# Stick-breaking attention phase: reordered weight chunks, PSUM bank assignment and overlap of the last two head pairs across the tensor, scalar and vector engines

A Trainium2 kernel in raw Bass, reviewed for correctness before it was run.

## The reference

~~~python
import math
import jax, jax.numpy as jnp
from jax import lax
import numpy as np
D_MODEL = 2048
BATCH = 1
SEQ = 256
DEPTH = 1
CHUNK = 64
SB_HEADS = 8
SB_HEAD_DIM = 128
SB_WIDTH = SB_HEADS * SB_HEAD_DIM
SB_QBLOCK = 128
HG_HEADS = 8
HG_KEY_DIM = 128
HG_VAL_DIM = 128
HG_WIDTH = HG_HEADS * HG_KEY_DIM
HG_VWIDTH = HG_HEADS * HG_VAL_DIM
RMS_EPS = 1e-6
PEER_HEADS = 8
PEER_HALF = 128
PEER_QDIM = 2 * PEER_HALF
N_KEYS = 128
N_EXPERTS = N_KEYS * N_KEYS
PEER_TOPK = 16
PEER_TOKBLOCK = 128
DEEPNORM_ALPHA = (2.0 * DEPTH) ** 0.25
DEEPNORM_BETA = (8.0 * DEPTH) ** -0.25
LN_EPS = 1e-5
IN_SIZES = (SB_WIDTH, SB_WIDTH, SB_WIDTH,
            HG_WIDTH, HG_WIDTH, HG_VWIDTH, HG_VWIDTH,
            D_MODEL, D_MODEL)
IN_OFFSETS = tuple(int(v) for v in np.cumsum(IN_SIZES)[:-1])
D_IN = int(sum(IN_SIZES))
kernel_name = "hybrid_sb_hgrn2_peer_deepnorm_block"
def layer_norm(x, g, b):
    xf = x.astype(jnp.float32)
    mu = jnp.mean(xf, axis=-1, keepdims=True)
    var = jnp.mean(jnp.square(xf - mu), axis=-1, keepdims=True)
    y = (xf - mu) * lax.rsqrt(var + LN_EPS) * g.astype(jnp.float32) + b.astype(jnp.float32)
    return y.astype(x.dtype)
def split_heads(t, n_heads):
    bsz, seq, _ = t.shape
    return t.reshape(bsz, seq, n_heads, -1).transpose(0, 2, 1, 3)
def merge_heads(t):
    bsz, nh, seq, d = t.shape
    return t.transpose(0, 2, 1, 3).reshape(bsz, seq, nh * d)
def stick_breaking_attention(q, k, v):
    seq = q.shape[2]
    scale = 1.0 / math.sqrt(q.shape[-1])
    outs = []
    for blk in range(seq // SB_QBLOCK):
        start = blk * SB_QBLOCK
        end = start + SB_QBLOCK
        z = jnp.einsum('bhqd,bhkd->bhqk', q[:, :, start:end], k[:, :, :end]) * scale
        t_pos = start + jnp.arange(SB_QBLOCK)
        s_pos = jnp.arange(end)
        mask = s_pos[None, :] < t_pos[:, None]
        log_1mb = jnp.where(mask, jax.nn.log_sigmoid(-z), 0.0)
        tail = lax.cumsum(log_1mb, axis=3, reverse=True) - log_1mb
        w = jnp.where(mask, jnp.exp(jax.nn.log_sigmoid(z) + tail), 0.0)
        outs.append(jnp.einsum('bhqk,bhkd->bhqd', w, v[:, :, :end]))
    return jnp.concatenate(outs, axis=2)
def hgrn2_chunk_scan(q, k, log_f, v):
    bsz, nh, seq, dk = q.shape
    dv = v.shape[-1]
    nc = seq // CHUNK
    def to_chunks(t):
        return t.reshape(bsz, nh, nc, CHUNK, t.shape[-1]).transpose(2, 0, 1, 3, 4)
    causal = jnp.tril(jnp.ones((CHUNK, CHUNK), dtype=bool))
    def step(state, inp):
        qc, kc, lfc, vc = inp
        b = jnp.cumsum(lfc, axis=2)
        diff = b[:, :, :, None, :] - b[:, :, None, :, :]
        decay = jnp.exp(jnp.where(causal[:, :, None], diff, -jnp.inf))
        scores = jnp.einsum('bhtd,bhsd,bhtsd->bhts', qc, kc, decay)
        o = (jnp.einsum('bhts,bhse->bhte', scores, vc)
             + jnp.einsum('bhtd,bhde->bhte', qc * jnp.exp(b), state))
        b_last = b[:, :, -1:, :]
        new_state = (jnp.exp(b_last[:, :, 0, :])[..., None] * state
                     + jnp.einsum('bhsd,bhse->bhde', kc * jnp.exp(b_last - b), vc))
        return new_state, o
    init = jnp.zeros((bsz, nh, dk, dv), jnp.float32)
    _, o = lax.scan(step, init, (to_chunks(q), to_chunks(k), to_chunks(log_f), to_chunks(v)))
    return o.transpose(1, 2, 0, 3, 4).reshape(bsz, nh, seq, dv)
def hybrid_mixer(h, w_in, lower_bound, hg_norm_g, w_branch_a, w_branch_b, w_out):
    f32 = jnp.float32
    proj = h @ w_in
    sb_q, sb_k, sb_v, hg_q, hg_f, hg_i, hg_g, gate_a, gate_b = jnp.split(proj, IN_OFFSETS, axis=-1)
    a_out = stick_breaking_attention(split_heads(sb_q, SB_HEADS).astype(f32),
                                     split_heads(sb_k, SB_HEADS).astype(f32),
                                     split_heads(sb_v, SB_HEADS).astype(f32))
    a_out = merge_heads(a_out).astype(h.dtype)
    lb = lower_bound.astype(f32).reshape(HG_HEADS, 1, HG_KEY_DIM)
    fgate = lb + (1.0 - lb) * jax.nn.sigmoid(split_heads(hg_f, HG_HEADS).astype(f32))
    o = hgrn2_chunk_scan(split_heads(hg_q, HG_HEADS).astype(f32), 1.0 - fgate, jnp.log(fgate),
                         split_heads(hg_i, HG_HEADS).astype(f32))
    o = o * lax.rsqrt(jnp.mean(jnp.square(o), axis=-1, keepdims=True) + RMS_EPS)
    b_out = (merge_heads(o) * hg_norm_g.astype(f32)
             * jax.nn.silu(hg_g.astype(f32))).astype(h.dtype)
    merged = jax.nn.sigmoid(gate_a) * (a_out @ w_branch_a) + jax.nn.sigmoid(gate_b) * (b_out @ w_branch_b)
    return merged @ w_out
def peer_ffn(h, w_q, sub_keys, u_tab, v_tab):
    bsz, seq, d = h.shape
    n_tok = bsz * seq
    hf = h.reshape(n_tok, d)
    q = (hf @ w_q).reshape(n_tok, PEER_HEADS, 2, PEER_HALF).astype(jnp.float32)
    half_scores = jnp.einsum('thpd,hpnd->thpn', q, sub_keys.astype(jnp.float32))
    s_top, i_top = lax.top_k(half_scores, PEER_TOPK)
    cand = (s_top[:, :, 0, :, None] + s_top[:, :, 1, None, :]).reshape(n_tok, PEER_HEADS, -1)
    cand_idx = (i_top[:, :, 0, :, None] * N_KEYS + i_top[:, :, 1, None, :]).reshape(n_tok, PEER_HEADS, -1)
    best, pos = lax.top_k(cand, PEER_TOPK)
    expert_idx = jnp.take_along_axis(cand_idx, pos, axis=-1)
    gates = jax.nn.softmax(best, axis=-1).astype(h.dtype)
    n_blk = n_tok // PEER_TOKBLOCK
    def block(args):
        xb, ib, gb = args
        act = jnp.einsum('td,thkd->thk', xb, u_tab[ib])
        w = gb * jax.nn.gelu(act, approximate=False)
        return jnp.einsum('thk,thkd->td', w, v_tab[ib])
    out = lax.map(block, (hf.reshape(n_blk, PEER_TOKBLOCK, d),
                          expert_idx.reshape(n_blk, PEER_TOKBLOCK, PEER_HEADS, PEER_TOPK),
                          gates.reshape(n_blk, PEER_TOKBLOCK, PEER_HEADS, PEER_TOPK)))
    return out.reshape(bsz, seq, d)
def setup_inputs(seed: int = 0) -> dict:
    key = jax.random.key(seed)
    ks = jax.random.split(key, 20)
    def nrm(k, shape, scale):
        return jax.random.normal(k, shape, jnp.float32) * scale
    L = DEPTH
    return {
        "x": nrm(ks[0], (BATCH, SEQ, D_MODEL), 1.0),
        "c": nrm(ks[1], (BATCH, D_MODEL), 1.0),
        "w_ada": nrm(ks[2], (L, D_MODEL, 6 * D_MODEL), 0.5 * D_MODEL ** -0.5),
        "b_ada": nrm(ks[3], (L, 6 * D_MODEL), 0.01),
        "w_in": nrm(ks[4], (L, D_MODEL, D_IN), D_MODEL ** -0.5),
        "hg_lb_logits": nrm(ks[5], (DEPTH + 1, HG_WIDTH), 0.1),
        "hg_norm_g": 1.0 + nrm(ks[6], (L, HG_VWIDTH), 0.02),
        "w_branch_a": nrm(ks[7], (L, SB_WIDTH, D_MODEL), SB_WIDTH ** -0.5),
        "w_branch_b": nrm(ks[8], (L, HG_VWIDTH, D_MODEL), HG_VWIDTH ** -0.5),
        "w_out": nrm(ks[9], (L, D_MODEL, D_MODEL), DEEPNORM_BETA * D_MODEL ** -0.5),
        "ln1_g": 1.0 + nrm(ks[10], (L, D_MODEL), 0.02),
        "ln1_b": nrm(ks[11], (L, D_MODEL), 0.02),
        "peer_wq": nrm(ks[12], (L, D_MODEL, PEER_HEADS * PEER_QDIM), D_MODEL ** -0.5),
        "peer_subkeys": nrm(ks[13], (L, PEER_HEADS, 2, N_KEYS, PEER_HALF), PEER_HALF ** -0.5),
        "peer_u": nrm(ks[14], (L, N_EXPERTS, D_MODEL), D_MODEL ** -0.5),
        "peer_v": nrm(ks[15], (L, N_EXPERTS, D_MODEL), DEEPNORM_BETA),
        "ln2_g": 1.0 + nrm(ks[16], (L, D_MODEL), 0.02),
        "ln2_b": nrm(ks[17], (L, D_MODEL), 0.02),
    }
def reference(x, c, w_ada, b_ada, w_in, hg_lb_logits, hg_norm_g, w_branch_a, w_branch_b, w_out,
              ln1_g, ln1_b, peer_wq, peer_subkeys, peer_u, peer_v, ln2_g, ln2_b):
    lower_bounds = jnp.cumsum(jax.nn.softmax(hg_lb_logits.astype(jnp.float32), axis=0), axis=0)
    cond = jax.nn.silu(c)
    for layer in range(DEPTH):
        mod = cond @ w_ada[layer] + b_ada[layer]
        shift1, scale1, gate1, shift2, scale2, gate2 = [m[:, None, :] for m in jnp.split(mod, 6, axis=-1)]
        h = x * (1.0 + scale1) + shift1
        y = hybrid_mixer(h, w_in[layer], lower_bounds[layer], hg_norm_g[layer],
                         w_branch_a[layer], w_branch_b[layer], w_out[layer])
        x = layer_norm(DEEPNORM_ALPHA * x + (1.0 + gate1) * y, ln1_g[layer], ln1_b[layer])
        h = x * (1.0 + scale2) + shift2
        y = peer_ffn(h, peer_wq[layer], peer_subkeys[layer], peer_u[layer], peer_v[layer])
        x = layer_norm(DEEPNORM_ALPHA * x + (1.0 + gate2) * y, ln2_g[layer], ln2_b[layer])
    return x
_drawn_inputs = setup_inputs
def setup_inputs(seed=0):
    import zlib
    import numpy as np
    out = dict(_drawn_inputs(seed))
    spreads = {}
    factors = {'hg_norm_g': 3.181, 'ln2_g': 2.899, 'ln2_b': 2.826}
    for name, (base, spread) in spreads.items():
        noise = np.random.default_rng([zlib.crc32(name.encode()), seed]).standard_normal(out[name].shape)
        drawn = base * np.exp(spread * noise) if base else spread * noise
        out[name] = __import__('jax').numpy.asarray(drawn.astype(out[name].dtype))
    for name, factor in factors.items():
        out[name] = (out[name] * factor).astype(out[name].dtype)
    return out
~~~

## The kernel before

This version passed the check below.

Parts that the change does not touch are left out, as marked.

~~~python
import itertools
import math
from contextlib import ExitStack, contextmanager
import numpy as np
import concourse.bass as bass
from concourse import mybir
F32 = mybir.dt.float32
U32 = mybir.dt.uint32
ALU = mybir.AluOpType
ACT = mybir.ActivationFunctionType
AX_X = mybir.AxisListType.X
ds = bass.ds
P = 128
TOKENS = 256
BLOCKS = TOKENS // P
D_MODEL = 2048
KT = D_MODEL // P
HEADS = 8
HEAD_DIM = 128
COLS = 256
PAIRS = HEADS * HEAD_DIM // COLS
CHUNK = KT * COLS
BRANCH_KT = HEADS * HEAD_DIM // P
LEVELS = 7
ADA_COLS = 4096
TOPK = 16
SLOTS = HEADS * TOPK
N_KEYS = 128
U_RING, V_RING = 5, 5
DENSE = 32
FIRST_DENSE = N_KEYS - DENSE
GATHERED = FIRST_DENSE * N_KEYS
BATCH = 512 // DENSE
BATCHES = TOKENS // BATCH
MASKS = 8
QUADS = 4
GROUP = P // QUADS
QCOLS = D_MODEL // QUADS
ALPHA = 2.0 ** 0.25
LN_EPS = 1e-5
RMS_EPS = 1e-6
Z_SCALE = 1.0 / math.sqrt(HEAD_DIM)
LOWEST = -3.0e38
EARLY_PAIRS = 3
EARLY_TILES = EARLY_PAIRS * 2 * COLS // P
EARLY_STEPS = KT // 2
MOD_COLS = 4 * P
TURNED = 4
QUERY_ORDER = tuple(4 * (2 * i + c) + k for i in range(2) for k in range(4) for c in range(2))
V_BANKS, V_SLOTS, V_TURNS = (7, 2, 2, 2), (0, 1, 2, 2), (0, 0, 0, 1)
ATTN0 = 0
HGRN0 = ATTN0 + PAIRS + 2
GATE0 = HGRN0 + 4 * PAIRS
GATES = D_MODEL // COLS
OUT0 = GATE0 + 3 * GATES
QUERY0 = OUT0 + D_MODEL // COLS
N_CHUNKS = QUERY0 + D_MODEL // COLS
C_IDENT = 0
C_ONES = C_IDENT + P
C_LATER = C_ONES + P
C_BEFORE = C_LATER + P
C_LEVELS = C_BEFORE + 3 * P
C_IOTA = C_LEVELS + 8 * P
C_SAME = C_IOTA + N_KEYS
C_MEAN = C_SAME + GROUP
C_QUAD = C_MEAN + P
C_END = C_QUAD + QUADS
def constants():
    c = np.zeros((P, C_END), np.float32)
    s, t = np.arange(P)[:, None], np.arange(P)[None, :]
    c[:, C_IDENT:C_ONES] = s == t
    c[:, C_ONES:C_LATER] = 1.0
    c[:, C_LATER:C_BEFORE] = s > t
    before = c[:, C_BEFORE:C_LEVELS].reshape(P, 3, P)
    before[:, 0] = s < t
    before[:, 1] = 1.0
    before[:, 2] = s < t
    levels = c[:, C_LEVELS:C_IOTA].reshape(P, 8, P)
    levels[:, 0] = s == t
    for n in range(LEVELS):
        half = 1 << n
        levels[:, n + 1] = (s // (2 * half) == t // (2 * half)) & (s // half % 2 == 0) & (t // half % 2 == 1)
    c[:, C_IOTA:C_SAME] = np.arange(N_KEYS)
    c[:, C_SAME:C_MEAN] = s % GROUP == t[:, :GROUP]
    c[:, C_MEAN:C_QUAD] = (s % GROUP == t % GROUP) / QUADS
    c[:, C_QUAD:C_END] = QUADS * (s // GROUP == np.arange(QUADS))
    return c
class Steps:
# ... lines 89 to 108 left out
def block_kernel(nc, consts, x_rows, x_t, cond_cols, ada_early, ada_late, bias_cols, bias_late, w_early, weights, lb_logits, norm_gain,
                 ln_cols, ln_rows, subkeys_t, expert_u, expert_v, dense_u, x_mid, mod2, out):
    with ExitStack() as ctx:
        def sb(name, shape, dt=F32):
            return ctx.enter_context(nc.sbuf_tensor(name, shape, dt))
        def sem(name):
            return ctx.enter_context(nc.semaphore(name))
# ... lines 116 to 127 left out
        buf_a = sb("buf_a", [P, CHUNK])
        h_t = buf_a[:].rearrange("p (k t) -> p k t", k=KT)
        xr = buf_a[:].rearrange("p (b n) -> p b n", b=BLOCKS)
        buf_b = sb("buf_b", [P, CHUNK])
        merged_t = buf_b[:].rearrange("p (k t) -> p k t", k=KT)
        qk_t = buf_b[:].rearrange("p (i c h t) -> p i c h t", i=PAIRS, c=2, h=2)
        decay = buf_b[:].rearrange("p (l m t) -> p l m t", l=8, m=4)
        h2 = buf_b[:].rearrange("p (b n) -> p b n", b=BLOCKS)
# ... lines 136 to 186 left out
        WORK = 5088
# ... lines 188 to 238 left out
        ps = ctx.enter_context(nc.psum_tensor("ps", [P, 8, 512], F32))
        s_const, s_x, s_cols = sem("const_loaded"), sem("x_loaded"), sem("cols_loaded")
        s_bias = sem("late_bias_loaded")
        loaded = [sem(f"slot{s}_loaded") for s in range(4)]
        used = [sem1(f"slot{s}_used") for s in range(4)]
        ada_loaded = [sem(f"ada{s}_loaded") for s in range(2)]
# ... lines 245 to 250 left out
        s_mod, s_modc, s_h = sem("mod_products"), sem("mod_cols_ready"), sem("h_ready")
        s_q, s_k, s_v, s_z, s_log = sem("q_ready"), sem("k_ready"), sem("v_ready"), sem("scores"), sem("log_ready")
        s_pen, s_tail, s_u, s_wexp, s_w = sem("penalty"), sem("tails"), sem("w_log"), sem("w_exp"), sem("w_ready")
        s_pv, s_at = sem("attn_products"), sem1("attn_ready")
        s_ef, s_f, s_lf, s_d, s_x2 = sem("f_exp"), sem("f_ready"), sem("f_log_ready"), sem("decay_logs"), sem("decay_exp")
        s_hq, s_hv, s_eg, s_g, s_x3 = sem("hq_ready"), sem("hv_ready"), sem("g_exp"), sem1("g_ready"), sem("factors")
# ... lines 257 to 283 left out
        block = ctx.enter_context(nc.Block())
        halves = [slice(0, D_MODEL // 2), slice(D_MODEL // 2, D_MODEL)]
        def wait_alone(engine, sem, value):
            engine.wait_ge(sem, value)
# ... lines 288 to 299 left out
        F_ATTN = (4, 4, 4, 4)
        F_HGRN = tuple(n + m * 2 for n, m in zip(F_ATTN, (1, 1, 1, 0)))
        F_GATE = tuple(n + PAIRS for n in F_HGRN)
        F_OUT = tuple(n + m * GATES for n, m in zip(F_GATE, (1, 1, 1, 0)))
        F_QUERY = tuple(n + 2 for n in F_OUT)
        F_END = tuple(n + m * 4 for n, m in zip(F_QUERY, (1, 1, 0, 0)))
        FIRST_MASKS = 5
        FIRST_BESIDE = 12
# ... lines 308 to 314 left out
        BEFORE_MASKS = 20
        DENSE_U_AT = shares(dense_steps[0], 4 * BEFORE_MASKS)
        for step, pieces in shares(dense_steps[1], 4 * (DENSE - BEFORE_MASKS)).items():
            DENSE_U_AT[step] = [4 * BEFORE_MASKS + i for i in pieces]
        DENSE_V_AT = shares(v_steps, 4 * DENSE)
        TOKENS_AT = shares(mask_steps, TOKENS)
        SOFT_AT = {choice_steps[4 * k - 2]: k for k in range(4, BLOCKS * HEADS)}
        BATCHES_OF_HEADS = [(0, 0, 1), (0, 1, 4), (0, 4, HEADS), (1, 0, HEADS)]
        QUADS_AT = {choice_steps[11]: ("experts", 1), choice_steps[14]: ("gates", 1), choice_steps[27]: ("experts", 2),
                    choice_steps[30]: ("gates", 2), (5, 1): ("experts", 3), (5, 2): ("gates", 3)}
        ACT_DELAY, MIX_DELAY = 2, 6
        GELU_AT, MIXED_AT, DONE_TOKENS = {}, {}, {}
# ... lines 327 to 331 left out
        WEIGH_AT, DONE_TILES = {}, {}
# ... lines 333 to 348 left out
        def _(sp):
# ... lines 350 to 354 left out
            for g in range(EARLY_STEPS):
                for a in range(2):
                    n = 2 * g + a
                    s = n % 4
                    sp.wait_ge(used[s], 1 + n // 4)
                    sp.dma_start(arena[:, s * CHUNK:(s + 1) * CHUNK], ada_early[n * P:(n + 1) * P, :]).then_inc(loaded[s], 16)
                sp.wait_ge(early_used[g % 2], 1 + g // 2)
                sp.dma_start(early_slot[g % 2].rearrange("p k n -> p (k n)"), w_early[g * P:(g + 1) * P, :])\
# ... lines 363 to 366 left out
            def stream(turns, first, slots, filled):
                with sp.Fori(0, turns) as i:
                    for s in slots:
                        sp.wait_ge(used[s], i + (1 + filled[s]))
                        sp.dma_start(arena[:, s * CHUNK:(s + 1) * CHUNK],
                                     weights[ds((i * len(slots) + first + s) * P, P), :]).then_inc(loaded[s], 16)
            stream(2, ATTN0, range(3), F_ATTN)
            stream(PAIRS, HGRN0, range(4), F_HGRN)
            stream(GATES, GATE0, range(3), F_GATE)
            sp.wait_ge(used[1], 1 + F_OUT[1])
# ... lines 377 to 384 left out
            for c in range(HEADS):
                s = c % 2
                sp.wait_ge(used[s], 1 + F_QUERY[s] + c // 2)
                sp.dma_start(arena[:, s * CHUNK:(s + 1) * CHUNK], weights[(QUERY0 + c) * P:(QUERY0 + c + 1) * P, :]).then_inc(loaded[s], 16)
                if c == 2:
                    sp.wait_ge(s_x1, 2)
# ... lines 391 to 465 left out
                        wait_alone(pool, s_exq, (2, 5, HEADS + 1).index(n) + 2)
                    if n > 1:
                        gather_v(n - 1, e)
                    elif V_RING <= e + 1 < TOPK:
                        gather_v(0, e + 1)
            for e in range(TOPK):
                gather_v(BLOCKS * HEADS - 1, e)
        @block.scalar
        def _(act_e):
            me = Steps(act_e, act_step)
            run = nc.scalar.activation
            act_e.wait_ge(s_cols, 80)
            run(cond_sig, cond_in, ACT.Exp, scale=-1.0).then_inc(s_sig, 1)
            act_e.wait_ge(s_cond, 1)
            run(logits, logits, ACT.Exp).then_inc(s_sig, 1)
            act_e.wait_ge(s_x, 16)
            act_e.wait_ge(s_modc, 1)
            for g in range(EARLY_STEPS):
                act_e.wait_ge(s_mod, g + 1)
                for k in range(2 * g, 2 * g + 2):
                    me.step(run(shift1[:, k:k + 1], ps[:, 6 + g % 2, k % 2:k % 2 + 1], ACT.Identity, bias=shift1_bias[:, k:k + 1]))
                    me.step(run(scale1[:, k:k + 1], ps[:, 6 + g % 2, 2 + k % 2:3 + k % 2], ACT.Identity, bias=scale1_bias[:, k:k + 1]))
                me.settle()
                for k in range(2 * g, 2 * g + 2):
                    run(h_t[:, k], h_t[:, k], ACT.Identity, bias=shift1[:, k:k + 1], scale=scale1[:, k:k + 1]).then_inc(s_h, 1)
            def q_copy(pair, bank):
                run(qk_t[:, pair, 0], ps[:, bank, :].rearrange("p (h t) -> p h t", h=2), ACT.Copy, scale=Z_SCALE).then_inc(s_q, 1)
            def v_copy(pair):
                act_e.wait_ge(used[V_SLOTS[pair]], 1 + F_ATTN[V_SLOTS[pair]] + V_TURNS[pair] + 1)
                run(v_rows, ps[:, V_BANKS[pair], :].rearrange("p (b n) -> p b n", b=2), ACT.Copy).then_inc(s_v, 1)
            act_e.wait_ge(s_first_mod, 1)
            for pair in (0, 2, 1):
                q_copy(pair, 2 * pair)
            v_copy(0)
            for pair in range(PAIRS):
                act_e.wait_ge(s_z, pair + 1)
                me.link(run(a_exp, ps[:, 3:5, 0:384], ACT.Abs))
                me.link(run(a_exp, a_exp, ACT.Exp, scale=-1.0))
                run(a_log, a_exp, ACT.Ln, bias=1.0).then_inc(s_log, 1)
                act_e.wait_ge(s_u, pair + 1)
                run(a_w, a_w, ACT.Exp).then_inc(s_wexp, 1)
                act_e.wait_ge(s_pv, pair + 1)
                run(attn_t[:, 2 * pair:2 * pair + 2, :], ps[:, 7, :].rearrange("p (h t) -> p h t", h=2), ACT.Copy).then_inc(s_at, 1)
                if pair == EARLY_PAIRS - 1:
                    act_e.wait_ge(used[0], 1 + F_ATTN[0] + 2)
                    q_copy(EARLY_PAIRS, 0)
                if pair + 1 < PAIRS:
                    v_copy(pair + 1)
            with me.loop(PAIRS, 5) as i:
                act_e.wait_ge(used[0], i + (1 + F_HGRN[0] + 1))
                act_e.wait_ge(s_bt, 1 + i)
                run(f_gate, ps[:, 0, :], ACT.Exp, scale=-1.0).then_inc(s_ef, 1)
                act_e.wait_ge(s_f, i * 2 + 2)
                run(f_log, f_gate, ACT.Ln).then_inc(s_lf, 1)
                act_e.wait_ge(used[1], i + (1 + F_HGRN[1] + 1))
                run(hq_t, ps[:, 1, :], ACT.Copy).then_inc(s_hq, 1)
                act_e.wait_ge(s_d, i + 1)
                run(decay[:, 0:4], decay[:, 0:4], ACT.Exp).then_inc(s_x2, 1)
                run(decay[:, 4:8], decay[:, 4:8], ACT.Exp).then_inc(s_x2, 1)
                act_e.wait_ge(used[2], i + (1 + F_HGRN[2] + 1))
                run(hv_rows, ps[:, 2, :].rearrange("p (b n) -> p b n", b=2), ACT.Copy).then_inc(s_hv, 1)
                act_e.wait_ge(s_cr, i + 1)
                run(cross_t, ps[:, 2, 0:256].rearrange("p (h t) -> p h t", h=2), ACT.Copy).then_inc(s_crr, 1)
                act_e.wait_ge(s_o, i + 1)
                for m in range(4):
                    me.step(run(masked[:, m], ps[:, 5, m * P:(m + 1) * P], ACT.Square, accum_out=sq_sum[:, m:m + 1]))
                me.settle()
                act_e.wait_ge(s_cleared, 1)
                me.link(run(rstd, sq_sum, ACT.Ln, scale=1.0 / HEAD_DIM, bias=rms_eps))
                run(rstd, rstd, ACT.Exp, scale=-0.5).then_inc(s_rs, 1)
                act_e.wait_ge(used[3], i + (1 + F_HGRN[3] + 1))
                run(g_exp, ps[:, 7, :], ACT.Exp, scale=-1.0).then_inc(s_eg, 1)
            act_e.wait_ge(s_bt, 1 + PAIRS)
            with me.loop(GATES, 0) as i:
                act_e.wait_ge(used[0], i + (1 + F_GATE[0] + 1))
                act_e.wait_ge(s_am, 1 + i)
                run(ga_exp, ps[:, 0, :], ACT.Exp, scale=-1.0).then_inc(s_ea, 1)
                act_e.wait_ge(used[1], i + (1 + F_GATE[1] + 1))
                act_e.wait_ge(s_bm, 1 + i)
                run(gb_exp, ps[:, 1, :], ACT.Exp, scale=-1.0).then_inc(s_eb, 1)
            for n in range(12):
                act_e.wait_ge(s_mm, n + 1)
# ... lines 548 to 625 left out
            def mask_cols(t):
# ... lines 627 to 630 left out
                run(col_mask[:, t % MASKS], distance[t // 2 % 2], ACT.Relu, bias=gate_t[:, t:t + 1], scale=minus_gate_t[:, t:t + 1])\
                    .then_inc(s_col, 1)
            def keep(h, b, halves):
                s = h % 2
                return run(kept_scores[b][:, 2 * h + halves.start:2 * h + halves.stop, :],
                           ps[:, 4 + b, (2 * s + halves.start) * N_KEYS:(2 * s + halves.stop) * N_KEYS].rearrange("p (c n) -> p c n", n=N_KEYS),
                           ACT.Copy)
            def h2_rows(b, groups):
# ... lines 639 to 684 left out
            for n in range(1, BLOCKS * HEADS):
                for e in range(TOPK):
# ... lines 687 to 690 left out
                    if (n, e) in QUADS_AT:
                        of, i = QUADS_AT[n, e]
                        (experts_to_quads if of == "experts" else gates_to_quads)(i)
                    if n == FIRST_MASKS and e == 0:
                        for b in range(BLOCKS):
# ... lines 696 to 706 left out
        LEVEL_BANKS = (3, 5, 0, 3)
        @block.tensor
        def _(pe):
            mm = nc.tensor.matmul
            def project_t(bank, slot, rhs, tiles=KT, first=0, halves=range(2)):
                for c in halves:
                    for k in range(tiles):
                        last = mm(ps[:, bank, c * TOKENS:(c + 1) * TOKENS], ring[slot][:, first + k, c * P:(c + 1) * P],
                                  rhs[:, k, :], start=(k == 0), stop=(k == tiles - 1))
                return last
            def project_rows(bank, slot, lhs, blocks=range(BLOCKS)):
                for b in blocks:
                    for k in range(KT):
# ... lines 720 to 723 left out
            for g in range(EARLY_STEPS):
# ... lines 725 to 729 left out
                for k in range(2):
                    pe.wait_ge(s_h, 2 * g + k + 1)
                    for c in range(EARLY_TILES):
                        first, end = g == 0 and k == 0, g == EARLY_STEPS - 1 and k == 1
                        last = mm(ps[:, c // 2, c % 2 * TOKENS:(c % 2 + 1) * TOKENS], early_slot[g % 2][:, k, c * P:(c + 1) * P],
                                  h_t[:, 2 * g + k, :], start=first and c % 2 == 0, stop=end, skip_group_check=True)
                if g == EARLY_STEPS - 1:
                    last.then_inc(s_first_mod, 1)
                else:
                    last.then_inc(early_used[g % 2], 1)
            def scores(pair):
                for h in range(2):
                    mm(ps[:, 3 + h, 0:256], qk_t[:, pair, 1, h, 0:P], qk_t[:, pair, 0, h, :], start=True, stop=True)
                    last = mm(ps[:, 3 + h, 256:384], qk_t[:, pair, 1, h, P:2 * P], qk_t[:, pair, 0, h, P:2 * P], start=True, stop=True)
                last.then_inc(s_z, 1)
            def tails(pair):
                pe.wait_ge(s_pen, pair + 1)
                for h in range(2):
                    mm(ps[:, 5 + h, 0:384], later, a_pen[:, h, :], start=True, stop=False, skip_group_check=True)
                    last = mm(ps[:, 5 + h, P:2 * P], ones, a_pen[:, h, 256:384], start=False, stop=True, skip_group_check=True)
                last.then_inc(s_tail, 1)
            def attend(pair):
                pe.wait_ge(s_v, pair + 1)
                pe.wait_ge(s_w, pair + 1)
                pe.wait_ge(s_at, 1 + pair)
                for h in range(2):
                    mm(ps[:, 7, h * 256:(h + 1) * 256], v_rows[:, 0, h * P:(h + 1) * P], a_w[:, h, 0:256],
                       start=True, stop=False, skip_group_check=True)
                    last = mm(ps[:, 7, h * 256 + P:(h + 1) * 256], v_rows[:, 1, h * P:(h + 1) * P], a_w[:, h, 256:384],
                              start=False, stop=True, skip_group_check=True)
                last.then_inc(s_pv, 1)
            pe.wait_ge(loaded[0], (F_ATTN[0] + 1) * 16)
            project_rows(V_BANKS[0], 0, h_t, [0])
            project_rows(V_BANKS[0], 0, h_t, [1]).then_inc(used[0], 1)
            pe.wait_ge(s_const, 16)
            pe.wait_ge(s_q, EARLY_PAIRS)
            pe.wait_ge(s_k, EARLY_PAIRS)
            scores(0)
            pe.wait_ge(loaded[1], (F_ATTN[1] + 1) * 16)
            project_rows(V_BANKS[1], 1, h_t, [0])
            tails(0)
            project_rows(V_BANKS[1], 1, h_t, [1]).then_inc(used[1], 1)
            attend(0)
            scores(1)
            pe.wait_ge(loaded[2], (F_ATTN[2] + 1) * 16)
            pe.wait_ge(s_v, 2)
            project_rows(V_BANKS[2], 2, h_t, [0])
            tails(1)
            project_rows(V_BANKS[2], 2, h_t, [1]).then_inc(used[2], 1)
            attend(1)
            scores(2)
            pe.wait_ge(loaded[0], (F_ATTN[0] + 2) * 16)
            project_t(0, 0, h_t, halves=[0])
            tails(2)
            project_t(0, 0, h_t, halves=[1]).then_inc(used[0], 1)
            attend(2)
            pe.wait_ge(loaded[1], (F_ATTN[1] + 2) * 16)
            project_t(1, 1, h_t).then_inc(used[1], 1)
            pe.wait_ge(loaded[2], (F_ATTN[2] + 2) * 16)
            pe.wait_ge(s_v, 3)
            project_rows(V_BANKS[3], 2, h_t, [0])
            pe.wait_ge(s_q, PAIRS)
            pe.wait_ge(s_k, PAIRS)
            scores(3)
            project_rows(V_BANKS[3], 2, h_t, [1]).then_inc(used[2], 1)
            tails(3)
            attend(3)
            pe.wait_ge(s_at, 1 + PAIRS)
            with pe.Fori(0, PAIRS) as i:
                pe.wait_ge(loaded[0], i * 16 + (F_HGRN[0] + 1) * 16)
                project_t(0, 0, h_t).then_inc(used[0], 1)
                pe.wait_ge(loaded[1], i * 16 + (F_HGRN[1] + 1) * 16)
                project_t(1, 1, h_t).then_inc(used[1], 1)
                pe.wait_ge(loaded[2], i * 16 + (F_HGRN[2] + 1) * 16)
                project_rows(2, 2, h_t).then_inc(used[2], 1)
                pe.wait_ge(s_x3, i + 1)
                pe.wait_ge(s_hv, i + 1)
                for h in range(2):
                    last = mm(ps[:, 2, h * P:(h + 1) * P], decay[:, 0, 2 * h], decay[:, 0, 2 * h + 1], start=True, stop=True)
                last.then_inc(s_cr, 1)
                for m in range(4):
                    bank = LEVEL_BANKS[m]
                    if m == 3:
                        pe.wait_ge(s_lvr, i * 4 + 1)
                    mm(ps[:, bank, 0:P], f_key[:, m * P:(m + 1) * P], hq_t[:, m * P:(m + 1) * P], start=True, stop=True)
                    for n in range(1, 8):
                        last = mm(ps[:, bank + n // 4, n % 4 * P:(n % 4 + 1) * P], decay[:, n, m], decay[:, n, m],
                                  start=True, stop=True)
                    last.then_inc(s_lv, 1)
                pe.wait_ge(loaded[3], i * 16 + (F_HGRN[3] + 1) * 16)
                pe.wait_ge(s_g, 1 + i)
                project_t(7, 3, h_t, halves=[0])
                pe.wait_ge(s_crr, i + 1)
                pe.wait_ge(s_lvr, i * 4 + 2)
                for m in range(4):
                    h, b = m // 2, m % 2
                    pe.wait_ge(s_sc, i * 4 + (m + 2))
                    last = mm(ps[:, 5, m * P:(m + 1) * P], score_t[:, m], hv_rows[:, b, h * P:(h + 1) * P],
                              start=True, stop=(b == 0))
                    if b:
                        last = mm(ps[:, 5, m * P:(m + 1) * P], cross_t[:, h], hv_rows[:, 0, h * P:(h + 1) * P],
                                  start=False, stop=True)
                last.then_inc(s_o, 1)
                project_t(7, 3, h_t, halves=[1]).then_inc(used[3], 1)
                pe.wait_ge(s_on, i + 1)
                for m in range(4):
                    last = nc.tensor.transpose(ps[:, 6, m * P:(m + 1) * P], o_norm[:, m], ident)
                last.then_inc(s_tr, 1)
            with pe.Fori(0, GATES) as i:
                pe.wait_ge(loaded[0], i * 16 + (F_GATE[0] + 1) * 16)
                pe.wait_ge(s_ea, 1 + i)
                project_t(0, 0, h_t).then_inc(used[0], 1)
                pe.wait_ge(loaded[1], i * 16 + (F_GATE[1] + 1) * 16)
                pe.wait_ge(s_eb, 1 + i)
                project_t(1, 1, h_t).then_inc(used[1], 1)
                pe.wait_ge(loaded[2], i * 16 + (F_GATE[2] + 1) * 16)
                pe.wait_ge(s_am, 1 + i)
                project_t(2, 2, attn_t, BRANCH_KT).then_inc(s_a, 1)
                pe.wait_ge(s_bm, 1 + i)
                pe.wait_ge(s_bt, 1 + PAIRS)
                project_t(3, 2, hgrn_t, BRANCH_KT, BRANCH_KT).then_inc(used[2], 1)
            def spread_mod_rows(which):
                for n in which:
# ... lines 853 to 865 left out
            for i in range(2):
                for s in range(4):
                    pe.wait_ge(loaded[s], (F_OUT[s] + i + 1) * 16)
                    if i:
                        pe.wait_ge(s_y, 2 + s)
                    project_rows(s, s, merged_t).then_inc(used[s], 1)
                    if (i, s) == (1, 0):
                        pe.wait_ge(s_modl, 16)
# ... lines 874 to 889 left out
            def query_of_first(b):
                for i, k in enumerate(QUERY_ORDER):
                    pe.wait_ge(s_h2a if k // 4 % 2 else s_h2v, b * KT // 2 + i // 2 + 1)
                    last = mm(ps[:, 6 + b, 0:2 * P], h2_t[:, k, b * P:(b + 1) * P], ring[0][:, k, :], start=i == 0, stop=i == KT - 1)
                last.then_inc(s_q0, 1)
# ... lines 895 to 904 left out
            turn(0, range(TURNED))
            pe.wait_ge(loaded[0], (F_QUERY[0] + 1) * 16)
            pe.wait_ge(s_row, 1 + 13)
            query_of_first(0)
# ... lines 909 to 964 left out
            def spread_gates(t):
# ... lines 966 to 970 left out
                if t % 2 == 0:
                    pe.wait_ge(s_col, t // 2 + 1)
                else:
                    pe.wait_ge(s_colv, t // 2 + 1)
                mm(ps[:, 6 + i % 2, t % BATCH * DENSE:(t % BATCH + 1) * DENSE], col_mask[:, t % MASKS], row_mask[i % 2][:, t % BATCH, :],
# ... lines 976 to 982 left out
            for h in range(1, HEADS):
                s = h % 2
                pe.wait_ge(loaded[s], (F_QUERY[s] + h // 2 + 1) * 16)
                for i in range(4):
                    for k in range(8 * (i % 2), 8 * (i % 2) + 8):
# ... lines 988 to 1006 left out
            for n in range(1, BLOCKS * HEADS + 1):
# ... lines 1008 to 1013 left out
                if n == HEADS + 1:
                    pe.wait_ge(s_dw, BATCHES)
                for e in range(FIRST_BESIDE if n == 1 else 0, TOPK):
                    weigh_row(n - 1, e)
                    for i in DENSE_U_AT.get((n, e), ()):
# ... lines 1019 to 1029 left out
        def _(dve):
# ... lines 1031 to 1045 left out
            me.link(v.tensor_tensor(lb, logits[:, 0], lb_sum, ALU.mult))
            me.link(v.tensor_scalar(lb_rest, lb, -1.0, 1.0, ALU.mult, ALU.add))
            v.tensor_scalar(scale1_bias, scale1_bias, 1.0, None, ALU.add).then_inc(s_modc, 1)
            for g in range(EARLY_STEPS):
                total = mod_sum[g % 2]
                if g > 1:
                    dve.wait_ge(s_mod, g - 1)
                for a in range(2):
                    n = 2 * g + a
                    s = n % 4
                    tile = arena[:, s * CHUNK:(s + 1) * CHUNK].rearrange("p (r n) -> p r n", r=KT // 2)
                    dve.wait_ge(loaded[s], (n // 4 + 1) * 16)
                    for r in range(KT // 2):
                        factor = cond[:, a * KT // 2 + r:a * KT // 2 + r + 1]
                        if a == 0 and r == 0:
                            row = v.tensor_scalar(total, tile[:, r], factor, None, ALU.mult)
                        else:
                            row = v.scalar_tensor_tensor(out=total, in0=tile[:, r], scalar=factor, in1=total, op0=ALU.mult, op1=ALU.add)
                        if r < KT // 2 - 1:
                            me.link(row)
                    row.then_inc(used[s], 1)
                    if a == 0:
                        dve.wait_ge(used[s], 2 + n // 4)
            dve.wait_ge(s_first_mod, 1)
            for pair in range(EARLY_PAIRS):
                v.tensor_copy(qk_t[:, pair, 1], ps[:, 2 * pair + 1, :].rearrange("p (h t) -> p h t", h=2)).then_inc(s_k, 1)
            dve.wait_ge(s_const, 16)
            for pair in range(PAIRS):
                dve.wait_ge(s_log, pair + 1)
                z = ps[:, 3:5, 0:384]
                me.link(v.scalar_tensor_tensor(out=a_exp, in0=z, scalar=0.0, in1=a_log, op0=ALU.max, op1=ALU.add))
                for h in range(2):
                    last = v.scalar_tensor_tensor(out=a_pen[:, h], in0=a_exp[:, h], scalar=-1.0, in1=before, op0=ALU.mult, op1=ALU.mult)
                last.then_inc(s_pen, 1)
                me.link(v.tensor_tensor(a_w, z, a_exp, ALU.subtract))
                dve.wait_ge(s_tail, pair + 1)
                v.tensor_tensor(a_w, ps[:, 5:7, 0:384], a_w, ALU.add).then_inc(s_u, 1)
                dve.wait_ge(s_wexp, pair + 1)
                for h in range(2):
                    last = v.tensor_tensor(a_w[:, h], a_w[:, h], before, ALU.mult)
                last.then_inc(s_w, 1)
                if pair == EARLY_PAIRS - 1:
                    dve.wait_ge(used[1], 1 + F_ATTN[1] + 2)
                    v.tensor_copy(qk_t[:, EARLY_PAIRS, 1], ps[:, 1, :].rearrange("p (h t) -> p h t", h=2)).then_inc(s_k, 1)
            def ada_tile(s, sums, k, turn):
                dve.wait_ge(ada_loaded[s], turn * 16 + 16)
                dve.wait_ge(ada_used[1 - s], turn + (1 + s))
                v.scalar_tensor_tensor(out=sums, in0=ada_slot[s], scalar=cond[:, ds(k, 1)], in1=sums,
                                       op0=ALU.mult, op1=ALU.add).then_inc(ada_used[s], 1)
            dve.wait_ge(s_bias, 16)
            sums = mod_rows[:, 0:ADA_COLS]
            with me.loop(PAIRS, 9) as i:
                dve.wait_ge(s_ef, i + 1)
                me.link(v.tensor_scalar(f_gate, f_gate, 1.0, None, ALU.add))
                me.link(v.reciprocal(f_gate, f_gate))
                for h in range(2):
                    v.tensor_scalar(f_gate[:, h * 256:(h + 1) * 256], f_gate[:, h * 256:(h + 1) * 256],
                                    lb_rest[:, ds(i * 2 + h, 1)], lb[:, ds(i * 2 + h, 1)], ALU.mult, ALU.add).then_inc(s_f, 1)
                dve.wait_ge(s_f, i * 2 + 2)
                me.step(v.tensor_scalar(f_key, f_gate, -1.0, 1.0, ALU.mult, ALU.add))
                dve.wait_ge(s_lf, i + 1)
                for m in range(4):
                    me.step(v.tensor_tensor_scan(f_cum[:, m * P:(m + 1) * P], ones, f_log[:, m * P:(m + 1) * P], 0.0, ALU.mult, ALU.add))
                me.settle()
                cum = f_cum.rearrange("p (h b t) -> p h b t", h=2, b=2)
                far = decay[:, 0].rearrange("p (h b) t -> p h b t", h=2)
                for h in range(2):
                    end = cum[:, h, 0, P - 1:P]
                    v.tensor_scalar(far[:, h, 0], cum[:, h, 0], -1.0, end, ALU.mult, ALU.add)
                    v.tensor_copy(far[:, h, 1], cum[:, h, 1])
                for n in range(LEVELS):
                    half = 1 << n
                    c = f_cum.rearrange("p (g a t) -> p g a t", a=2, t=half)
                    d = decay[:, n + 1].rearrange("p m t -> p (m t)").rearrange("p (g a t) -> p g a t", a=2, t=half)
                    end = c[:, :, 0, half - 1:half].to_broadcast([P, 256 // half, half])
                    v.tensor_tensor(d[:, :, 0], end, c[:, :, 0], ALU.subtract)
                    last = v.tensor_tensor(d[:, :, 1], c[:, :, 1], end, ALU.subtract)
# ... lines 1123 to 1251 left out
            def choice(k):
                b, h = k // HEADS, k % HEADS
                own = slice(h * TOPK, (h + 1) * TOPK)
                values, indices = [top_v[:, c] for c in range(2)], [top_i[:, c] for c in range(2)]
                source = [first_source[:, c] if k == 0 else kept_scores[b][:, 2 * h + c, :] for c in range(2)]
                left = [rest[:, c] for c in range(2)]
                wait_alone(dve, *((s_first, 1) if k == 0 else (s_kept, h + 1)))
                best8(values, source)
                strike(values, indices, source, left)
# ... lines 1261 to 1368 left out
            def weigh_dense(i):
# ... lines 1370 to 1375 left out
                for r, first, end in parts:
                    own = dense_act[r][:, first - 16 * r:end - 16 * r, i * BATCH:(i + 1) * BATCH]
                    if end <= done:
                        last = v.tensor_tensor(own, own, spread_gates[:, first:end, :], ALU.mult)
                    else:
                        last = v.tensor_copy(own, spread_gates[:, first:end, :])
                    if (r, first, end) != parts[-1]:
# ... lines 1383 to 1417 left out
                        pass
                if n == HEADS:
                    weigh_dense(BATCHES - 1)
            weigh(BLOCKS * HEADS - 1)
            add_to_rows(0, range(QUADS))
            add_to_rows(1, [QUADS])
            moments(0, range(QUADS))
            finish_group(0, 0)
            finish_group(0, 1)
            moments(1, [QUADS])
            add_to_rows(2, [QUADS + 1])
            finish_group(0, 2)
            finish_group(0, 3)
            finish_group(1, QUADS)
            moments(2, [QUADS + 1])
            finish_group(2, QUADS + 1)
            add_to_rows(3, [QUADS + 2])
            moments(3, [QUADS + 2])
            finish_group(3, QUADS + 2)
            add_to_rows(4, [QUADS + 3])
            moments(4, [QUADS + 3])
            finish_group(4, QUADS + 3)
def kernel(x, c, w_ada, b_ada, w_in, hg_lb_logits, hg_norm_g, w_branch_a, w_branch_b, w_out,
           ln1_g, ln1_b, peer_wq, peer_subkeys, peer_u, peer_v, ln2_g, ln2_b):
    import concourse.bacc as bacc
    from concourse.bass_utils import run_bass_kernel_spmd
    def f32(a):
        return np.asarray(a)
    def chunked(w):
        rows, n = w.shape
        return w.reshape(rows // P, P, n // COLS, COLS).transpose(2, 1, 0, 3).reshape(n // COLS, P, rows // P * COLS)
    w = chunked(f32(w_in)[0])
    sb_q, sb_k, sb_v, hg_q, hg_f, hg_i, hg_g = (w[n * PAIRS:(n + 1) * PAIRS] for n in range(7))
    early = np.stack([sb_q[:EARLY_PAIRS], sb_k[:EARLY_PAIRS]], axis=1).reshape(EARLY_PAIRS * 2, P, EARLY_STEPS, 2, COLS)
    attention = np.stack([sb_v[0], sb_v[1], sb_v[2], sb_q[3], sb_k[3], sb_v[3]])
    ada = f32(w_ada)[0]
    ada_early = ada[:, :ADA_COLS].reshape(2, KT // 2, P, 2, EARLY_STEPS, 2 * P).transpose(4, 0, 2, 1, 3, 5)
    gate_a, gate_b = w[7 * PAIRS:7 * PAIRS + GATES], w[7 * PAIRS + GATES:]
    branches = np.concatenate([chunked(f32(w_branch_a)[0]), chunked(f32(w_branch_b)[0])], axis=2)
    def woven(*roles):
        return np.stack(roles, axis=1).reshape(-1, P, CHUNK)
    weights = np.concatenate([attention, woven(hg_f, hg_q, hg_i, hg_g), woven(gate_a, gate_b, branches),
                              chunked(f32(w_out)[0]), chunked(f32(peer_wq)[0])])
    x = f32(x)[0]
    arrays = {
        "consts": constants(),
        "x_rows": x.reshape(BLOCKS, P, D_MODEL).transpose(1, 0, 2),
        "x_t": x.reshape(TOKENS, KT, P).transpose(2, 1, 0).reshape(P, CHUNK),
        "cond_cols": f32(c)[0].reshape(KT, P).T,
        "ada_early": ada_early.reshape(2 * EARLY_STEPS * P, CHUNK),
        "ada_late": ada[:, ADA_COLS:],
        "bias_cols": f32(b_ada)[0, :ADA_COLS].reshape(2 * KT, P).T,
        "bias_late": f32(b_ada)[:, ADA_COLS:],
        "w_early": early.transpose(2, 1, 3, 0, 4).reshape(EARLY_STEPS * P, 4 * EARLY_TILES * P // 2),
        "weights": weights.reshape(N_CHUNKS * P, CHUNK),
        "lb_logits": f32(hg_lb_logits).reshape(2, HEADS, HEAD_DIM).transpose(2, 0, 1),
        "norm_gain": f32(hg_norm_g)[0].reshape(HEADS, HEAD_DIM).T,
        "ln_cols": np.concatenate([f32(a)[0].reshape(KT, P).T for a in (ln1_g, ln1_b)], axis=1),
        "ln_rows": np.stack([f32(a)[0] for a in (ln1_g, ln1_b, ln2_g, ln2_b)]),
        "subkeys_t": f32(peer_subkeys)[0].reshape(2 * HEADS, N_KEYS, P).transpose(2, 0, 1),
        "expert_u": f32(peer_u)[0],
        "expert_v": f32(peer_v)[0],
        "dense_u": f32(peer_u)[0, GATHERED:].reshape(DENSE, N_KEYS, KT, P).transpose(0, 3, 2, 1).reshape(DENSE * P, D_MODEL),
    }
    nc = bacc.Bacc("TRN2", target_bir_lowering=False, num_devices=1)
    arrays = {n: np.ascontiguousarray(a) for n, a in arrays.items()}
    args = [nc.dram_tensor(n, a.shape, F32, kind="ExternalInput").ap() for n, a in arrays.items()]
    out = nc.dram_tensor("out", (TOKENS, D_MODEL), F32, kind="ExternalOutput").ap()
    x_mid = nc.dram_tensor("x_mid", (P, BLOCKS * D_MODEL), F32, kind="Internal").ap()
    mod2 = nc.dram_tensor("mod2", (1, 2 * D_MODEL), F32, kind="Internal").ap()
# ... lines 1488 to 1491 left out
~~~

## The change

The change streams the fourth pair's query and key weights ahead of the third and fourth value chunks, so that `scores(3)` can be issued before `attend(2)`. The scalar engine's loop is split into `softplus`, `weights_exp` and `attn_copy`, so the fourth pair's softplus runs while the third pair's attention product is still in progress. Slot and turn tables, bank choices and waits follow the new order. Explicit waits on `s_pv` and `s_u` replace orderings that the old sequence gave for free.

~~~diff
--- before.py
+++ after.py
@@ -46,9 +46,9 @@
 EARLY_STEPS = KT // 2
 MOD_COLS = 4 * P
 TURNED = 4
 QUERY_ORDER = tuple(4 * (2 * i + c) + k for i in range(2) for k in range(4) for c in range(2))
-V_BANKS, V_SLOTS, V_TURNS = (7, 2, 2, 2), (0, 1, 2, 2), (0, 0, 0, 1)
+V_BANKS, V_SLOTS, V_TURNS = (7, 2, 2, 2), (0, 1, 1, 2), (0, 0, 1, 1)
 ATTN0 = 0
 HGRN0 = ATTN0 + PAIRS + 2
 GATE0 = HGRN0 + 4 * PAIRS
 GATES = D_MODEL // COLS
@@ -496,22 +496,36 @@
             act_e.wait_ge(s_first_mod, 1)
             for pair in (0, 2, 1):
                 q_copy(pair, 2 * pair)
             v_copy(0)
-            for pair in range(PAIRS):
+            def softplus(pair):
                 act_e.wait_ge(s_z, pair + 1)
                 me.link(run(a_exp, ps[:, 3:5, 0:384], ACT.Abs))
                 me.link(run(a_exp, a_exp, ACT.Exp, scale=-1.0))
                 run(a_log, a_exp, ACT.Ln, bias=1.0).then_inc(s_log, 1)
+            def weights_exp(pair):
                 act_e.wait_ge(s_u, pair + 1)
                 run(a_w, a_w, ACT.Exp).then_inc(s_wexp, 1)
+            def attn_copy(pair):
                 act_e.wait_ge(s_pv, pair + 1)
                 run(attn_t[:, 2 * pair:2 * pair + 2, :], ps[:, 7, :].rearrange("p (h t) -> p h t", h=2), ACT.Copy).then_inc(s_at, 1)
-                if pair == EARLY_PAIRS - 1:
-                    act_e.wait_ge(used[0], 1 + F_ATTN[0] + 2)
+            for pair in range(PAIRS - 1):
+                softplus(pair)
+                weights_exp(pair)
+                if pair == PAIRS - 2:
+                    break
+                attn_copy(pair)
+                if pair == 0:
+                    v_copy(1)
+                else:
+                    act_e.wait_ge(used[2], 1 + F_ATTN[2] + 1)
                     q_copy(EARLY_PAIRS, 0)
-                if pair + 1 < PAIRS:
-                    v_copy(pair + 1)
+            v_copy(2)
+            softplus(3)
+            attn_copy(2)
+            v_copy(3)
+            weights_exp(3)
+            attn_copy(3)
             with me.loop(PAIRS, 5) as i:
                 act_e.wait_ge(used[0], i + (1 + F_HGRN[0] + 1))
                 act_e.wait_ge(s_bt, 1 + i)
                 run(f_gate, ps[:, 0, :], ACT.Exp, scale=-1.0).then_inc(s_ef, 1)
@@ -771,29 +785,29 @@
             project_rows(V_BANKS[1], 1, h_t, [1]).then_inc(used[1], 1)
             attend(0)
             scores(1)
             pe.wait_ge(loaded[2], (F_ATTN[2] + 1) * 16)
-            pe.wait_ge(s_v, 2)
-            project_rows(V_BANKS[2], 2, h_t, [0])
+            project_t(0, 2, h_t, halves=[0])
             tails(1)
-            project_rows(V_BANKS[2], 2, h_t, [1]).then_inc(used[2], 1)
+            project_t(0, 2, h_t, halves=[1]).then_inc(used[2], 1)
             attend(1)
             scores(2)
             pe.wait_ge(loaded[0], (F_ATTN[0] + 2) * 16)
-            project_t(0, 0, h_t, halves=[0])
+            project_t(1, 0, h_t, halves=[0])
             tails(2)
-            project_t(0, 0, h_t, halves=[1]).then_inc(used[0], 1)
-            attend(2)
+            project_t(1, 0, h_t, halves=[1]).then_inc(used[0], 1)
             pe.wait_ge(loaded[1], (F_ATTN[1] + 2) * 16)
-            project_t(1, 1, h_t).then_inc(used[1], 1)
-            pe.wait_ge(loaded[2], (F_ATTN[2] + 2) * 16)
-            pe.wait_ge(s_v, 3)
-            project_rows(V_BANKS[3], 2, h_t, [0])
+            project_rows(V_BANKS[2], 1, h_t, [0])
             pe.wait_ge(s_q, PAIRS)
             pe.wait_ge(s_k, PAIRS)
+            pe.wait_ge(s_u, PAIRS - 1)
             scores(3)
+            project_rows(V_BANKS[2], 1, h_t, [1]).then_inc(used[1], 1)
+            attend(2)
+            pe.wait_ge(loaded[2], (F_ATTN[2] + 2) * 16)
+            project_rows(V_BANKS[3], 2, h_t, [0])
+            tails(3)
             project_rows(V_BANKS[3], 2, h_t, [1]).then_inc(used[2], 1)
-            tails(3)
             attend(3)
             pe.wait_ge(s_at, 1 + PAIRS)
             with pe.Fori(0, PAIRS) as i:
                 pe.wait_ge(loaded[0], i * 16 + (F_HGRN[0] + 1) * 16)
@@ -1076,17 +1090,19 @@
                 me.link(v.scalar_tensor_tensor(out=a_exp, in0=z, scalar=0.0, in1=a_log, op0=ALU.max, op1=ALU.add))
                 for h in range(2):
                     last = v.scalar_tensor_tensor(out=a_pen[:, h], in0=a_exp[:, h], scalar=-1.0, in1=before, op0=ALU.mult, op1=ALU.mult)
                 last.then_inc(s_pen, 1)
+                if pair:
+                    dve.wait_ge(s_pv, pair)
                 me.link(v.tensor_tensor(a_w, z, a_exp, ALU.subtract))
                 dve.wait_ge(s_tail, pair + 1)
                 v.tensor_tensor(a_w, ps[:, 5:7, 0:384], a_w, ALU.add).then_inc(s_u, 1)
                 dve.wait_ge(s_wexp, pair + 1)
                 for h in range(2):
                     last = v.tensor_tensor(a_w[:, h], a_w[:, h], before, ALU.mult)
                 last.then_inc(s_w, 1)
                 if pair == EARLY_PAIRS - 1:
-                    dve.wait_ge(used[1], 1 + F_ATTN[1] + 2)
+                    dve.wait_ge(used[0], 1 + F_ATTN[0] + 2)
                     v.tensor_copy(qk_t[:, EARLY_PAIRS, 1], ps[:, 1, :].rearrange("p (h t) -> p h t", h=2)).then_inc(s_k, 1)
             def ada_tile(s, sums, k, turn):
                 dve.wait_ge(ada_loaded[s], turn * 16 + 16)
                 dve.wait_ge(ada_used[1 - s], turn + (1 + s))
@@ -1448,9 +1464,9 @@
         return w.reshape(rows // P, P, n // COLS, COLS).transpose(2, 1, 0, 3).reshape(n // COLS, P, rows // P * COLS)
     w = chunked(f32(w_in)[0])
     sb_q, sb_k, sb_v, hg_q, hg_f, hg_i, hg_g = (w[n * PAIRS:(n + 1) * PAIRS] for n in range(7))
     early = np.stack([sb_q[:EARLY_PAIRS], sb_k[:EARLY_PAIRS]], axis=1).reshape(EARLY_PAIRS * 2, P, EARLY_STEPS, 2, COLS)
-    attention = np.stack([sb_v[0], sb_v[1], sb_v[2], sb_q[3], sb_k[3], sb_v[3]])
+    attention = np.stack([sb_v[0], sb_v[1], sb_q[3], sb_k[3], sb_v[2], sb_v[3]])
     ada = f32(w_ada)[0]
     ada_early = ada[:, :ADA_COLS].reshape(2, KT // 2, P, 2, EARLY_STEPS, 2 * P).transpose(4, 0, 2, 1, 3, 5)
     gate_a, gate_b = w[7 * PAIRS:7 * PAIRS + GATES], w[7 * PAIRS + GATES:]
     branches = np.concatenate([chunked(f32(w_branch_a)[0]), chunked(f32(w_branch_b)[0])], axis=2)
~~~

## The check

The check is the build for the chip, then a run in the instruction-level simulator with its race detector on. The run must end, and the outputs must be finite and agree with the reference within bounds. The ways it can end:

A. it passes
B. a data race: two accesses to the same memory (SBUF, PSUM or DRAM) that nothing orders, a PSUM bank conflict among them
C. a semaphore race: a wait that different increments can meet, or an increment or clear that is not ordered with a wait and can change what the wait sees
D. deadlock or hang: instructions wait on each other for ever, whether the build finds the cycle, the simulator stops, or the run times out
E. NaN or inf turns up in an output or on the way
F. wrong values: finite, but they differ from the reference by more than the check allows
G. a read of memory that was never written or still holds another tile's data, or an access out of bounds
H. the build refuses the kernel: no space, an operand or instruction that the hardware rules do not allow, or a check of the builder such as low-precision accumulation
I. the chip stops the program with an error

## The review, before the run

**Chunk order.** `stream(2, ATTN0, range(3), F_ATTN)` puts chunk `i*3+s` in slot `s`. The new stack gives slot 0 v0 then k3, slot 1 v1 then v2, and slot 2 q3 then v3. PE consumes slots 0, 1, 2, 0, 1, 2 in exactly that order. `V_SLOTS=(0,1,1,2)` and `V_TURNS=(0,0,1,1)` match.

**Slot counts.** Each `used[s]` stands at 5 after the early tiles, and for slots 0 to 2 gains two, reaching 7.
- `v_copy` waits for used[0]≥6, used[1]≥6, used[1]≥7 and used[2]≥7, which are the increments after v0, v1, v2 and v3.
- `q_copy(3)` waits for used[2]≥6 (q3, bank 0).
- The DVE key copy waits for used[0]≥7 (k3, bank 1).
- The HGRN stream still begins at 7 for slots 0 to 2.

**PSUM banks.**
- Banks 0 and 1 are rewritten after PE passed `s_q`≥3 and `s_k`≥3, so q0 and k0 have been read. HGRN reuses them after `s_q`≥4 and `s_k`≥4.
- Bank 2: v2 follows `attend(1)`, which waits for `s_v`≥2. v3 follows `attend(2)`, which waits for `s_v`≥3. The removed standalone `s_v` waits are therefore covered.
- Banks 3 and 4: `scores(3)` no longer follows `attend(2)`. `pe.wait_ge(s_u, PAIRS - 1)` puts it after DVE's last read of `z` for pair 2, and `s_k`≥4 is later still.
- Banks 5 and 6: `tails(3)` follows `attend(2)`, hence `s_w`≥3, hence DVE's read of tails 2.
- Bank 7: `attend` waits for `s_at`≥1+pair, and `s_at` starts at 1. `attend(3)` needs 4, which `attn_copy(2)` supplies.
- Accumulation: each interleaved group sits in its own bank. A second half's `start` clears only flags of a finished half. The Trainium skill's "PSUM — Partial Sum Buffer" says such a start clears bits, not data.

**SBUF buffers.**
- `v_rows`: `v_copy(2)` follows `attn_copy(1)` (`s_pv`≥2), and `v_copy(3)` follows `attn_copy(2)` (`s_pv`≥3). No attend is still reading.
- `a_w`: `softplus(3)` no longer implies that `attend(2)` has ended, so DVE could overwrite `a_w` under it. `if pair: dve.wait_ge(s_pv, pair)` stands before the subtraction and closes this.
- `a_exp`, `a_log`: `softplus(3)` follows `weights_exp(2)` (`s_u`≥3), and `s_z`=4 follows DVE's whole pair 2.
- `a_pen`: the pair 3 write follows DVE's own wait for `s_tail`≥3.
- `qk_t` pair 3 is a separate quarter of `buf_b`, so the earlier q copy overwrites no live pair.

**Deadlock walk, pairs 2 and 3.**
1. ACT finishes `attn_copy(1)`, `q_copy(3)` (used[2]=6 precedes `attend(1)`), `softplus(2)` and `weights_exp(2)`, then waits for used[1]≥7.
2. DVE reaches `s_u`=3 after `tails(2)`, then `s_w`=3, then copies k3, giving `s_k`=4. k3 needs nothing later from ACT.
3. PE runs `scores(3)`, finishes v2 (used[1]=7) and waits in `attend(2)` for `s_v`≥3, which ACT supplies next.
4. ACT runs `softplus(3)`, and DVE gives `s_pen`=4 before its wait for `s_pv`≥3. `attend(2)` gives that, needing `s_at`≥3, which is already there.
5. PE runs `tails(3)` and finishes v3. ACT passes `attn_copy(2)`, `v_copy(3)` and `weights_exp(3)`, and `attend(3)` follows. No cycle.

**Semaphores.** `s_pv`, `s_u`, `s_v`, `s_q` and `s_k` each have one producing engine in the code shown. PE's `used` increments follow all of DVE's early ones through `s_h`. Step counts per engine are unchanged, and added waits do not count as steps.

**Numerics.** The arithmetic is the same, with `Z_SCALE` still applied in `q_copy`. Every v copy targets the bank its projection wrote.

**Least trust.** The layout of `a_exp`, `a_log`, `a_w` and `v_rows` inside the work area is not shown. `softplus(3)` now writes `a_exp` and `a_log` while `attend(2)` may still read `a_w` and `v_rows`. If `a_log` shared bytes with `a_w`, the `s_pv` wait would come too late. The distinct names and a 5088-column area against about 3600 needed make that unlikely.

Chances: A 84%, B 6%, C 2%, D 3%, E 1%, F 2%, G 1%, H 0.5%, I 0.5%.

Forecast: A

## The result

The version passed the check. It also gave the right result on a Trainium2 chip.

## Which parts matter

Each of these was run through the same check:

- the change without its part at lines 505 to 778 (from `act_e.wait_ge(s_u, pair + 1)`) of the kernel before: deadlocked ("DeadlockException: Deadlock detected! / simulate(): machine quiescent with 44 timeline(s) still parked — deadlock: /   core 0 I-10099: parked on SemWait { wait: SyncWait { sync_type: semaphore, id: 135, ant_name: Some("log_ready"), wait_mode: sem_ge_imm, wait_value: Some(1), wait_reg: None }, receive_overhead_ns: 7 }")
- the change without its part at lines 782 to 795 (from `project_t(0, 0, h_t, halves=[0])`) of the kernel before: failed with a data race ("PsumBankConflict: PSUM bank conflict (core 0): Activation READ(ps) and the earlier PE WRITE(ps) both use PSUM bank 0, partitions 0-31, and nothing orders them: the earlier instruction is PE instruction #354 and engine Activation is only synchronized with PE instructions through #344. Two engines may not access one 2048-byte PSUM bank within the same 32-partition quadrant at the same time, reads included and whether or not their bytes overlap (here partitions 0-127 on PE and 0-127 on Activation): the bank is one single-ported RAM per partition and the har")
- the change without its part at lines 1088 to 1452 (from `dve.wait_ge(used[1], 1 + F_ATTN[1] + 2)`) of the kernel before: deadlocked ("DeadlockException: Deadlock detected! / simulate(): machine quiescent with 20 timeline(s) still parked — deadlock: /   core 0 I-10184: parked on SemWait { wait: SyncWait { sync_type: semaphore, id: 109, ant_name: Some("slot1_used"), wait_mode: sem_ge_imm, wait_value: Some(7), wait_reg: None }, receive_overhead_ns: 7 }")

## Why

**Slot tables, chunk order and PE code agree.** The new stack puts v0, k3 in slot 0, v1, v2 in slot 1 and q3, v3 in slot 2. PE consumes slots 0, 1, 2, 0, 1, 2. With `V_SLOTS=(0,1,1,2)` and `V_TURNS=(0,0,1,1)`, `v_copy` waits for used[0]≥6, used[1]≥6, used[1]≥7 and used[2]≥7, which are exactly the increments after the four value projections.

**The key copy must watch slot 0.** On PE, `pe.wait_ge(s_k, PAIRS)` precedes `project_rows(V_BANKS[2], 1, h_t, [1]).then_inc(used[1], 1)`, which brings used[1] to 7. With the last part left out, DVE comes to wait at `dve.wait_ge(used[1], 1 + F_ATTN[1] + 2)`, also 7, and the copy that raises `s_k` to 4 comes after that wait. DVE waits for PE's increment and PE waits for DVE's copy. The run deadlocked on `slot1_used` with wait value 7. The tool line names no engine; ACT's `v_copy(2)` waits for the same value. That run also restored the old host stack, whose wrong order never got as far as an output.

**q3 and k3 keep different banks.** q3 is still projected into bank 0 and k3 into bank 1, now from slots 2 and 0 (`project_t(1, 0, h_t, halves=[0])`). With the old PE lines from `project_t(0, 0, h_t, halves=[0])` on, PE wrote bank 0 a second time with nothing to order that write against ACT's read. The detector reported that conflict on bank 0. The ACT read is most likely `q_copy(EARLY_PAIRS, 0)`, released by used[2]≥6; the message does not name it.

**The run without lines 505 to 778 says little about ordering.** It keeps `def softplus(pair):` but drops its callers, so the old loop body becomes an uncalled function. No ACT instruction raises `s_log`, and the wait on `log_ready` for 1, the first pair's, never ends. That is how the text reads and it fits the value.

**`a_w` under `attend(2)`.** `scores(3)` now precedes `attend(2)` on PE, so `s_log`=4 no longer implies that `attend(2)` has read `a_w`. `dve.wait_ge(s_pv, pair)` before `me.link(v.tensor_tensor(a_w, z, a_exp, ALU.subtract))` orders it. For pairs 1 and 2 ACT's `attn_copy(pair - 1)` before `softplus(pair)` already implied it. Without the wait, pair 3 should race (not run).

**Banks 3 and 4.** `scores(3)` overwrites pair 2's scores. `pe.wait_ge(s_u, PAIRS - 1)` orders that after DVE's reads. In the printed code `s_k`≥4 already implies it, because the k3 copy follows DVE's wait for `s_wexp`≥3. The explicit wait therefore looks redundant (not run).

**Place of `v_copy(2)`.** It stands after `weights_exp(2)`. Had it stayed at the end of the second trip, ACT would wait for used[1]≥7 ahead of `softplus(2)`, DVE for `s_log`≥3 from that softplus, and PE in `tails(2)` for `s_pen`≥3 from DVE, ahead of that increment. That closes a cycle (not run).

**`v_rows`, banks 2 and 7.** `v_copy(2)` follows `attn_copy(1)` and `v_copy(3)` follows `attn_copy(2)`, so `s_pv` has passed the reader. The v2 and v3 projections follow `attend(1)` and `attend(2)`, whose `s_v` waits replace the two removed ones. `attend(3)` waits for `s_at`≥4, which `attn_copy(2)` gives.

**Not settled.** No run isolates the `s_pv` wait, the `s_u` wait, the slot tables or the host stack.

## On a chip

A simulator pass does not try the chip's own timing, but here the version also gave the right result on a Trainium2 chip. One chip result does not prove that every ordering holds for all timings; that rests on the waits in the code. The Trainium skill's page "PSUM — Partial Sum Buffer" says the hardware does not arbitrate colliding engines.

## The review in hindsight

The forecast was right. The deciding step was the deadlock walk: "k3 needs nothing later from ACT", together with PE finishing v2 (used[1]=7) only after `s_k`=4. The run that put DVE's wait back on slot 1 deadlocked at exactly that count, so the walk rested on an edge that matters. The slot count "The DVE key copy waits for used[0]≥7 (k3, bank 1)" named one of the two lines that run undid.

The slot counts gave q3 bank 0 and k3 bank 1, and the run with the old PE lines showed bank 0 in conflict between ACT and PE. The review also named the lost ordering on `a_w` and the line that restores it, though no run isolates that line. It noted that `s_k`≥4 makes the `s_u` wait the weaker of the two.

Its remaining doubt, that buffers in the work area might overlap, was reasonable on the printed code. The clean pass with the race detector on gave no sign of it.

## What to carry to other kernels

When weight chunks are reordered through a ring, check together the host packing, the slot and turn tables, the consumer's order and every wait on a slot's count. Here the run that left one wait on the old slot, with the old host stack beside it, deadlocked. When a projection writes a bank again, look for the engine still reading the old result there. When an engine's work is moved earlier, list what its old position ordered for free and find the wait that now orders each item.
